# A change to a kernel

A Trainium2 kernel in raw Bass for eight cores. Each change is traced through the code before it is run; then its result is given, and at the end why.

## The inputs

From the reference program:

~~~python
D_MODEL = 1024
BATCH = 8
SEQ = 2048
DEPTH = 1
DEC_BATCH = 128
DEC_SEQ = 1
PAST_LEN = 16384
PAGE_SIZE = 128
PLE_DIM = 256
MIX_WIDTH = D_MODEL
GLA_HEADS = 4
GLA_WIDTH = MIX_WIDTH // 2
GLA_DV = GLA_WIDTH // GLA_HEADS
GLA_DK = GLA_DV // 2
GLA_RANK = 16
GLA_GATE_NORM = 16.0
GLA_CHUNK = 64
CONV_WIDTH = MIX_WIDTH - GLA_WIDTH
CONV_GROUPS = 8
CONV_K = 3
D_FF = ((8 * D_MODEL // 3 + 127) // 128) * 128
EPS = 1e-6
N_NORMS = 8
SPLIT_SIZES = (GLA_HEADS * GLA_DK, GLA_HEADS * GLA_DK, GLA_WIDTH, GLA_WIDTH, GLA_RANK, CONV_WIDTH, CONV_WIDTH, CONV_WIDTH)
IN_COLS = sum(SPLIT_SIZES)
kernel_name = "hymba_gla_shortconv_macaron_decoder_step"
def setup_inputs(seed: int = 0) -> dict:
    key = jax.random.key(seed)
    ks = jax.random.split(key, 24)
    nrm = lambda k, shape, scale: jax.random.normal(k, shape, jnp.float32) * scale
    D = D_MODEL
    return {
        "x_prompt": nrm(ks[0], (BATCH, SEQ, D), 1.0),
        "x_sample": nrm(ks[1], (DEC_BATCH, DEC_SEQ, D), 1.0),
        "state_gla": nrm(ks[2], (DEPTH, DEC_BATCH, GLA_HEADS, GLA_DK, GLA_DV), 1.0),
        "state_conv": nrm(ks[3], (DEPTH, DEC_BATCH, CONV_K - 1, CONV_WIDTH), 1.0),
        "p_prompt": nrm(ks[4], (DEPTH, BATCH, SEQ, PLE_DIM), 1.0),
        "p_sample": nrm(ks[5], (DEPTH, DEC_BATCH, DEC_SEQ, PLE_DIM), 1.0),
        "norm_g": 1.0 + nrm(ks[6], (DEPTH, N_NORMS, D), 0.05),
        "w_in": nrm(ks[7], (DEPTH, D, IN_COLS), D ** -0.5),
        "w_gate_up": nrm(ks[8], (DEPTH, GLA_RANK, GLA_HEADS * GLA_DK), GLA_RANK ** -0.5),
        "b_gate": nrm(ks[9], (DEPTH, GLA_HEADS * GLA_DK), 0.1),
        "gla_norm_g": 1.0 + nrm(ks[10], (DEPTH, GLA_DV), 0.05),
        "conv_w": nrm(ks[11], (DEPTH, CONV_K, CONV_WIDTH), CONV_K ** -0.5),
        "w_out": nrm(ks[12], (DEPTH, MIX_WIDTH, D), MIX_WIDTH ** -0.5),
        "ffn1_gate": nrm(ks[13], (DEPTH, D, D_FF), D ** -0.5),
        "ffn1_up": nrm(ks[14], (DEPTH, D, D_FF), D ** -0.5),
        "ffn1_down": nrm(ks[15], (DEPTH, D_FF, D), D_FF ** -0.5),
        "ffn2_gate": nrm(ks[16], (DEPTH, D, D_FF), D ** -0.5),
        "ffn2_up": nrm(ks[17], (DEPTH, D, D_FF), D ** -0.5),
        "ffn2_down": nrm(ks[18], (DEPTH, D_FF, D), D_FF ** -0.5),
        "w_ple_proj": nrm(ks[19], (DEPTH, PLE_DIM, D), PLE_DIM ** -0.5),
        "w_ple_gate": nrm(ks[20], (DEPTH, D, D), D ** -0.5),
    }
~~~

## The kernel

This version passes the check below. Parts that the changes do not touch are left out, as marked.

~~~python
import contextlib
import numpy as np
import concourse.bass as bass
import concourse.mybir as mybir
from concourse.bass_utils import run_bass_kernel_spmd
F32 = mybir.dt.float32
F32R = mybir.dt.float32r
AF = mybir.ActivationFunctionType
ALU = mybir.AluOpType
NCORES = 8
D = 1024
SEQ = 2048
NS = 16
DFF = 2816
NJ = DFF // 128
PLE = 256
EPS = 1e-6
NTOK = SEQ + NS
TILES = [344] * 6
AHEAD = 6.0
RUN = 20.0
NWS = 20
COMPUTE = ("pe", "act", "dve", "pool")
C_ID, C_MK, C_ONE, C_EPS = 0, 128, 256, 384
C_W = 392
C_OD, C_OV, C_UN, C_LN, C_NI = 0, 128, 256, 384, 512
CR_W = 640
class Ref:
    __slots__ = ("base", "lo", "hi", "ap")
    def __init__(self, base, lo, hi, ap):
        self.base, self.lo, self.hi, self.ap = base, lo, hi, ap
class Buf:
    def __init__(self, name, t, P, W):
        self.name, self.t, self.P, self.W = name, t, P, W
    def v(self, lo, hi, p0=0, p1=None, r=False, a=None, sl=None):
        p1 = self.P if p1 is None else p1
        ap = self.t[p0:p1, lo:hi]
        if r:
            ap = ap.bitcast(F32R)
        if a is not None:
            ap = ap.rearrange("p (a b) -> p a b", a=a)
            if sl is not None:
                ap = ap[:, :, sl[0]:sl[1]]
        return Ref(self.name, lo, hi, ap)
class Prog:
    def __init__(self, nc, stack):
        self.nc, self.stack = nc, stack
        self.streams = {e: [] for e in ("pe", "act", "dve", "pool", "sp")}
        self.seq = {e: 0 for e in COMPUTE}
        self.esem = {e: stack.enter_context(nc.semaphore("s_" + e)) for e in COMPUTE}
        self.dsem, self.dcount = {}, {}
        self.known = {e: {} for e in self.streams}
        self.recs = {}
# ... lines 54 to 56 left out
        self.free = {e: 0.0 for e in self.streams}
        self.link = 0.0
        self.table = None
    def sbuf(self, name, P, W):
        t = self.stack.enter_context(self.nc.sbuf_tensor("sb_" + name, [P, W], F32))
        return Buf(name, t, P, W)
    def psum(self, name):
        t = self.stack.enter_context(self.nc.psum_tensor("ps_" + name, [128, 512], F32))
        self.psum_names.add(name)
        return Buf(name, t, 128, 512)
    def _deps_read(self, r, deps, eng):
        ps = r.base in self.psum_names
        for rec in self.recs.get(r.base, []):
            if ps or (rec[0] < r.hi and r.lo < rec[1]):
                if rec[2] is not None:
                    deps.add(rec[2])
                if ps:
                    for k_, v_ in rec[3].items():
                        if not (k_[0] == "e" and k_[1] == eng):
                            deps.add((k_[0], k_[1], v_))
    def _deps_write(self, w, deps):
        ps = w.base in self.psum_names
        for rec in self.recs.get(w.base, []):
            if ps or (rec[0] < w.hi and w.lo < rec[1]):
                if rec[2] is not None:
                    deps.add(rec[2])
                for k_, v_ in rec[3].items():
                    deps.add((k_[0], k_[1], v_))
    def _reg_read(self, r, tok):
        covered = False
        for rec in self.recs.setdefault(r.base, []):
            if rec[0] < r.hi and r.lo < rec[1]:
                k_ = (tok[0], tok[1])
                rec[3][k_] = max(rec[3].get(k_, 0), tok[2])
                covered = True
        if not covered:
            self.recs[r.base].append([r.lo, r.hi, None, {(tok[0], tok[1]): tok[2]}])
    def _reg_write(self, w, tok):
        lst = self.recs.setdefault(w.base, [])
        lst[:] = [rec for rec in lst if not (w.lo <= rec[0] and rec[1] <= w.hi)]
        lst.append([w.lo, w.hi, tok, {}])
    def ready(self, eng, reads, writes):
        deps = set()
        for r in reads:
            self._deps_read(r, deps, eng)
        for w in writes:
            self._deps_write(w, deps)
        return max([self.done.get(d, 0.0) for d in deps if not (d[0] == "e" and d[1] == eng == "pe")] + [0.0]) + 0.1
    def op(self, eng, fn, reads=(), writes=(), dma=None, ndma=1, is_output=False, dur=None, table=None):
        deps = set()
        for r in reads:
            self._deps_read(r, deps, eng)
        for w in writes:
            self._deps_write(w, deps)
        if dma is None:
            self.seq[eng] += 1
            tok = ("e", eng, self.seq[eng])
        else:
            if dma not in self.dsem:
                self.dsem[dma] = self.stack.enter_context(self.nc.semaphore("d_" + dma))
# ... lines 117 to 144 left out
        for key, val in need.items():
# ... lines 146 to 154 left out
    def finish_waits(self, eng="sp"):
        need = {}
        for d in self.out_tokens:
            key = (d[0], d[1])
            need[key] = max(need.get(key, 0), d[2])
        self.streams[eng].append((sorted(need.items()), None, None, 0))
    def emit(self, block):
        prog = self
        def sem(key):
            return prog.esem[key[1]] if key[0] == "e" else prog.dsem[key[1]]
        def run(engname, e):
            for waits, fn, tok, ndma in prog.streams[engname]:
                for key, val in waits:
                    e.wait_ge(sem(key), val)
                if fn is None:
                    continue
                res = fn(e)
                if tok[0] == "e":
                    ins = res[-1] if isinstance(res, (list, tuple)) else res
                    ins.then_inc(prog.esem[tok[1]], 1)
                else:
                    lst = res if isinstance(res, (list, tuple)) else [res]
                    assert len(lst) == ndma
                    for ins in lst:
                        ins.then_inc(prog.dsem[tok[1]], 16)
        @block.tensor
        def _(e):
            run("pe", e)
        @block.scalar
        def _(e):
            run("act", e)
        @block.vector
        def _(e):
            run("dve", e)
        @block.gpsimd
        def _(e):
            run("pool", e)
        @block.sync
        def _(e):
            run("sp", e)
class Tile:
    def __init__(self, idx, t0, n, ns):
        self.idx, self.t0, self.n, self.ns = idx, t0, n, ns
        self.npr = n - ns
        self.chunks = []
        lo = 0
# ... lines 201 to 204 left out
        o = {}
        o["om"] = 0
        o["E"] = 8 * n
        o["kt"] = 10 * n
# ... lines 209 to 211 left out
        o["sp"] = 18 * n
        o["kz"] = 16 * n + max(512 * len(self.chunks), 2 * n + 256 * len(self.chunks))
        o["p"] = 8 * n
        self.o = o
        self.words = max(NJ * n, o["kz"] + 512)
class Stream:
    def __init__(self, name, h, xn, W, rs, rq, sq, sb):
        self.name, self.h, self.xn, self.W, self.rs, self.rq, self.sq, self.sb = name, h, xn, W, rs, rq, sq, sb
        self.wi = 0
        self.rT = None
        self.tasks = []
        self.pin = None
        self.uc = None
        self.rel = 0
        self.nsq = 0
        self.work = 0.0
        self.end = 0.0
        self.stage = 0
def build_program():
    nc = bass.Bass("TRN2", target_bir_lowering=False)
    def din(name, shape):
        return nc.dram_tensor(name, list(shape), F32, kind="ExternalInput").ap()
    def dout(name, shape):
        return nc.dram_tensor(name, list(shape), F32, kind="ExternalOutput").ap()
# ... lines 236 to 256 left out
    y_d = dout("y", (D, NTOK))
    glap_d = dout("gla_p", (2, 128, 128))
    convp_d = dout("conv_p", (2, 512))
    glas_d = dout("gla_s", (2, 128, NS * 128))
    convs_d = dout("conv_s", (NS, 1024))
    tiles = []
    t0 = 0
    for i, n in enumerate(TILES):
        tiles.append(Tile(i, t0, n, NS if i == len(TILES) - 1 else 0))
        t0 += n
    assert t0 == NTOK
    NMAX = max(TILES)
    WMAX = max(t.words for t in tiles)
    with contextlib.ExitStack() as stack:
        P = Prog(nc, stack)
        cst = P.sbuf("cst", 128, C_W)
        csr = P.sbuf("csr", 128, CR_W)
        ngl = P.sbuf("ngl", 128, 64)
        nglh = P.sbuf("nglh", 128, 64)
        sm = P.sbuf("sm", 128, 16)
        wgu = P.sbuf("wgu", 16, 256)
        bgb = P.sbuf("bgb", 128, 256)
        wrs = P.sbuf("wrs", 128, 128)
        Sst = P.sbuf("Sst", 128, 256)
        Sr = [P.sbuf(f"Sr{i}", 128, 256) for i in range(2)]
        carry = P.sbuf("carry", 128, 8)
        tas = [P.sbuf(f"ta{i}", 128, 512) for i in range(3)]
        tbs = [P.sbuf(f"tb{i}", 128, 512) for i in range(2)]
        ucxs = [P.sbuf(f"ucx{i}", 128, NMAX + 2) for i in range(2)]
        vts = P.sbuf("vts", NS, 512)
        scb = P.sbuf("scb", 128, 4 * 2 * NS)
        cso = P.sbuf("cso", 128, 4 * 2 * NS)
        banks = [P.psum(f"bank{i}") for i in range(8)]
        streams = []
        for i, nm in enumerate("AB"):
            streams.append(Stream(nm, P.sbuf("h" + nm, 128, 8 * NMAX), P.sbuf("xn" + nm, 128, 8 * NMAX),
                                  P.sbuf("W" + nm, 128, WMAX), P.sbuf("rs" + nm, 128, NMAX), P.sbuf("rq" + nm, 128, NMAX),
                                  P.sbuf("sq" + nm, 128, max(4 * NMAX, 1024)), banks[i]))
        for s_ in streams:
            s_.rT = P.sbuf("rT" + s_.name, 128, 4)
            s_.uc = ucxs[streams.index(s_)]
        RW = nc.sbuf_bytes_remaining // 4 - 16
        RW -= RW % 8
        WR = P.sbuf("wring", 128, RW)
        block = stack.enter_context(nc.Block())
        rot = {"bank": 0, "ta": 0, "tb": 0, "am": 0, "oq": 0, "uc": 0}
        def ring(key, items):
            t = items[rot[key] % len(items)]
            rot[key] += 1
            return t
        held = set()
        cur = [streams[0]]
        last = {}
        def nb(hold=False):
            b = min((b_ for b_ in banks[2:] if b_.name not in held), key=lambda b_: (P.ready("pe", [], [b_.v(0, 512)]), last.get(b_.name, 0)))
            rot["bank"] += 1
            last[b.name] = rot["bank"]
            if hold:
                held.add(b.name)
            return b
        def hold():
            while 6 - len(held) < 2:
                yield None
            return nb(True)
        def drop(b):
            held.discard(b.name)
        def ta():
            return ring("ta", tas)
        def tb():
            return ring("tb", tbs)
        def dma_in(eng, name, dst, src):
            P.op(eng, lambda e: e.dma_start(out=dst.ap, in_=src), writes=[dst], dma=name)
        def dma_out(name, dst_ap, src):
            P.op("sp", lambda e: e.dma_start(out=dst_ap, in_=src.ap), reads=[src], dma=name, is_output=True)
        def mms(groups, cover, extra=()):
            def fn(e):
                for out, pairs, first, last in groups:
                    n_ = len(pairs)
                    for i, (a, b) in enumerate(pairs):
                        ins = e.matmul(out.ap, a.ap, b.ap, start=(first and i == 0), stop=(last and i == n_ - 1))
                return ins
            rd = list(extra)
            for g in groups:
                for a, b in g[1]:
                    rd += [a, b]
            us = sum(max(0.06 if a.ap.shape[-1] <= 16 else 0.111, (g[0].hi - g[0].lo) * 0.456e-3) for g in groups for a, b in g[1])
            P.op("pe", fn, reads=rd, writes=[cover], dur=us)
            cur[0].work += us
        def mm(out, pairs, first=True, last=True):
            mms([(out, pairs, first, last)], out)
        def transposes(items, cover):
            def fn(e):
                for out, in_, idn in items:
                    ins = e.transpose(out.ap, in_.ap, idn.ap)
                return ins
            rd = []
            for _, i, d in items:
                rd += [i, d]
            P.op("pe", fn, reads=rd, writes=[cover], dur=0.25 * len(items))
        def act(out, in_, func, bias=None, scale=None):
            kw, rd = {}, [in_]
            for k, v in (("bias", bias), ("scale", scale)):
                if v is not None:
                    kw[k] = v.ap if isinstance(v, Ref) else v
                    if isinstance(v, Ref):
                        rd.append(v)
            table = "silu" if func in (AF.Silu, AF.Tanh) else "ln" if func in (AF.Ln, AF.Exp) else None
            P.op("act", lambda e: e.activation(out=out.ap, in_=in_.ap, func=func, **kw), reads=rd, writes=[out], table=table)
        def tt(out, in0, in1, op, eng="dve"):
            P.op(eng, lambda e: e.tensor_tensor(out=out.ap, in0=in0.ap, in1=in1.ap, op=op), reads=[in0, in1], writes=[out])
        def stt(out, in0, scalar, in1, op0, op1):
            sc = scalar.ap if isinstance(scalar, Ref) else scalar
            rd = [in0, in1] + ([scalar] if isinstance(scalar, Ref) else [])
            P.op("dve", lambda e: e.scalar_tensor_tensor(out=out.ap, in0=in0.ap, scalar=sc, in1=in1.ap, op0=op0, op1=op1),
                 reads=rd, writes=[out])
        def ts(out, in0, s1, s2, op0, op1):
            P.op("dve", lambda e: e.tensor_scalar(out=out.ap, in0=in0.ap, scalar1=s1, scalar2=s2, op0=op0, op1=op1),
                 reads=[in0], writes=[out])
        def cp(out, in_, eng="dve"):
            if eng == "act":
                act(out, in_, AF.Copy)
            else:
                P.op(eng, lambda e: e.tensor_copy(out=out.ap, in_=in_.ap), reads=[in_], writes=[out])
        def memset(ref, val=0.0, eng="dve"):
            P.op(eng, lambda e: e.memset(ref.ap, val), writes=[ref])
        ident = lambda k=128: cst.v(C_ID, C_ID + k, 0, k)
# ... lines 383 to 385 left out
        gvec = lambda g, c, half=False: (nglh if half else ngl).v(g * 8 + c, g * 8 + c + 1)
        def halves(d, blk):
            return [(d, blk, 0, 1024), (d, blk, 1024, 2048)]
        def ffn_w(f):
            o = []
            for j in range(NJ):
                o += [(fA_d[f], j, 1024, 2048), (fA_d[f], j, 0, 1024)]
            return o + [(fB_d[f], mh, 0, 1408) for mh in range(16)]
# ... lines 394 to 406 left out
        def ple_w():
            o = []
            for m2 in range(4):
                o += halves(wpg_d, m2) + [(wpp_d, m2, 0, 512)]
            return o
# ... lines 412 to 417 left out
        def pump(limit=None):
            freed = min(s.rel for s in streams)
            while wst["issued"] < len(order):
                i = wst["issued"]
                if i - freed >= NWS or (limit is not None and i >= limit):
                    return
                d, blk, w0, w1 = order[i]
                words = w1 - w0
                lo = wst["pos"]
                if lo + words > RW:
                    lo = 0
                if any(place[k][0] < lo + words and lo < place[k][1] for k in range(freed, i)):
                    return
                place.append((lo, lo + words))
                wst["pos"] = lo + words
                wst["issued"] += 1
                dst = WR.v(lo, lo + words, r=True)
                src = d[blk * 128:(blk + 1) * 128, w0:w1]
                P.op("pool", (lambda o, s: lambda e: e.dma_start(out=o.ap, in_=s))(dst, src), reads=gate0 if i == 2 else (), writes=[dst],
                     dma=f"ws{i % NWS}")
        def get(S, d, blk, w0=0):
            i = S.wi
            assert order[i][0] is d and order[i][1] == blk and order[i][2] == w0, (i, blk)
            while True:
                pump()
                if i < wst["issued"]:
                    break
                yield None
            S.wi += 1
            base, top = place[i]
            w = lambda lo, hi: WR.v(base + lo, base + hi, r=True)
            w.all = WR.v(base, top)
            return w
        def release(S):
            S.rel = S.wi if S.pin is None else min(S.wi, S.pin)
            pump()
        def later(S, eng, reads, fn):
            S.tasks.append((eng, reads, fn))
        def run_task(S):
            eng, reads, fn = S.tasks.pop(0)
            fn()
        def drain(S):
            while S.tasks:
                run_task(S)
        def xall(S, n):
            return S.xn.v(0, 8 * n)
        def hv(S, c, n):
            return S.h.v(c * n, (c + 1) * n)
        def xv(S, c, n, r=True):
            return S.xn.v(c * n, (c + 1) * n, r=r)
        def wv_(S, T, name, lo, hi, p0=0, p1=128, r=True, **kw):
            return S.W.v(T.o[name] + lo, T.o[name] + hi, p0, p1, r=r, **kw)
        def two(ref, n):
            return Ref(ref.base, ref.lo, ref.hi, ref.ap.rearrange("p (a b) -> p a b", a=2))
        def both(ref, n):
            return Ref(ref.base, ref.lo, ref.hi, ref.ap.unsqueeze(1).to_broadcast([128, 2, n]))
        def pe(reads, writes=(), hot=False):
            return ("pe", reads, writes, hot)
        def other(eng, reads, writes=()):
            return (eng, reads, writes, True)
        def nsq(S, n, pair=False):
            if pair:
                S.nsq += S.nsq % 2
            k = S.nsq % 4
            S.nsq += 2 if pair else 1
            return S.sq.v(k * n, (k + (2 if pair else 1)) * n, r=True)
        def half_of(q, n, k):
            return Ref(q.base, q.lo + k * n, q.lo + (k + 1) * n, q.ap[:, k * n:(k + 1) * n])
        def stat(S, q, n, first, last):
            mm(S.sb.v(0, n), [(csr.v(C_OD, C_OD + 128, r=True), q)], first, last)
        def rsq(S, n, dst, eps):
            t = ta().v(0, n)
            act(t, S.sb.v(0, n), AF.Ln, bias=eps)
            act(dst.v(0, n), t, AF.Exp, scale=-0.5)
        def flush(S, n, pend, seen, total, keep=0):
            while len(pend) > keep:
                q = pend.pop(0)
                stat(S, q, n, seen[0] == 0, seen[0] == total - 1)
                seen[0] += 1
        def boundary(S, T, pend, seen, total, gpre, eps):
            n = T.n
            if pend:
                yield pe(pend, hot=True)
                flush(S, n, pend, seen, total)
            rsq(S, n, S.rq, eps)
            nxt, cnt = [], [0]
            def add_pair(c):
                u = S.xn.v(c * n, (c + 2) * n, r=True)
                un = S.xn.v(c * n, (c + 2) * n)
                hp = S.h.v(c * n, (c + 2) * n)
                yield other("dve", [S.rq.v(0, n), un], [hp])
                tt(two(u, n), two(un, n), both(S.rq.v(0, n), n), ALU.mult)
                tt(hp, hp, un, ALU.add)
            yield from add_pair(0)
            for c in range(0, 8, 2):
                if c < 6:
                    yield from add_pair(c + 2)
                hp = S.h.v(c * n, (c + 2) * n)
                yield other("act", [hp])
                q = nsq(S, n, True)
                act(q, hp, AF.Square)
                for k in range(2):
                    act(xv(S, c + k, n), hv(S, c + k, n), AF.Identity, scale=gvec(gpre, c + k))
                nxt += [half_of(q, n, 0), half_of(q, n, 1)]
                if c >= 2:
                    yield pe(nxt[0:2], hot=True)
                    flush(S, n, nxt, cnt, 8, 2)
            yield pe(nxt, hot=True)
            flush(S, n, nxt, cnt, 8)
            rsq(S, n, S.rs, eps1)
        def evac(S, T, m, bank, g, half, pend):
            n = T.n
            q = nsq(S, n)
            act(q, bank.v(0, n), AF.Square)
            act(xv(S, m, n), bank.v(0, n), AF.Identity, scale=gvec(g, m, half))
            pend.append(q)
        def unit(S, w, n, lo, bank, hold=True):
            yield pe([xall(S, n), w.all], [bank.v(0, n)])
            mm(bank.v(0, n), [(w(lo + k * 128, lo + (k + 1) * 128), xv(S, k, n)) for k in range(8)])
        def enter_stage(S, n, products):
            S.stage += 1
            S.end = S.work + products * n * 0.456e-3
        def ffn(S, T, f, gpost, gnext):
            n = T.n
            hid = lambda j: S.W.v(j * n, (j + 1) * n, r=True)
            enter_stage(S, n, 16 * NJ + 176)
            for j in range(NJ):
                w = yield from get(S, fA_d[f], j, 1024)
                bu_ = yield from hold()
                yield from unit(S, w, n, 0, bu_)
                release(S)
                w = yield from get(S, fA_d[f], j, 0)
                bg_ = yield from hold()
                yield from unit(S, w, n, 0, bg_)
                release(S)
                def gated(j=j, bu_=bu_, bg_=bg_):
                    t = ta().v(0, n)
                    tt(t, bg_.v(0, n), S.rs.v(0, n), ALU.mult)
                    act(t, t, AF.Silu)
                    tt(hid(j), bu_.v(0, n), t, ALU.mult)
                    drop(bu_)
                    drop(bg_)
                later(S, "dve", [bg_.v(0, n), S.rs.v(0, n)], gated)
            pend, seen = [], [0]
            drain(S)
            for m in range(8):
                bk = yield from hold()
                for half in range(2):
                    if half:
                        drain(S)
                    w = yield from get(S, fB_d[f], 2 * m + half)
                    yield pe([S.W.v(half * 11 * n, (half + 1) * 11 * n), w.all] + (pend if half else []), [bk.v(0, n)])
# ... lines 570 to 574 left out
                def out(m=m, bk=bk):
                    evac(S, T, m, bk, gpost, True, pend)
                    drop(bk)
                    if m == 4:
                        t = ta().v(0, n)
                        act(t, S.rs.v(0, n), AF.Ln)
                        q = nsq(S, n)
                        act(q, t, AF.Exp, scale=-2.0, bias=lneps)
                        pend.append(q)
# ... lines 584 to 608 left out
        def conv_chunk(S, T, c):
            for k in range(3):
                yield from conv_unit(S, T, c, k)
# ... lines 612 to 633 left out
        def gla_norm(bo, w, osq_ref, eng="act"):
            bq = nb()
            mm(bq.v(0, w), [(csr.v(C_OV, C_OV + 128, r=True), osq_ref)])
            tl = ta().v(0, w)
            act(tl, bq.v(0, w), AF.Ln, bias=eps1)
            rsh = tb().v(0, w)
            act(rsh, tl, AF.Exp, scale=-0.5)
            t2 = ta()
            stt(t2.v(0, w), bo.v(0, w), sm.v(0, 1), rsh, ALU.mult, ALU.mult)
            return t2
        def mixer(S, T):
# ... lines 645 to 647 left out
            enter_stage(S, n, 256)
            secs = [(lo, hi, False) for lo, hi in T.chunks] + ([(npr, n, True)] if ns else [])
            for hh in range(2):
                q0 = 64 * (1 - hh)
# ... lines 652 to 655 left out
            mm(bk.v(0, n, 0, 16), [(wrs.v(c * 16, (c + 1) * 16, r=True), xv(S, c, n)) for c in range(8)])
            yield other("dve", [bk.v(0, n), S.rs.v(0, n)])
            tt(W.v(o["kz"], o["kz"] + n, 0, 16, r=True), bk.v(0, n, 0, 16), S.rs.v(0, n, 0, 16), ALU.mult)
            drop(bk)
            tt(S.rq.v(0, n), S.rs.v(0, n), S.rs.v(0, n), ALU.mult)
            for i in range(4):
                w = yield from get(S, wg_d, i // 2, (i % 2) * 1024)
                bk = yield from hold()
                yield from unit(S, w, n, 0, bk)
                release(S)
                def out(i=i, bk=bk):
                    t = ta().v(0, n)
                    tt(t, bk.v(0, n), S.rs.v(0, n), ALU.mult)
                    act(wv_(S, T, "om", i * n, (i + 1) * n), t, AF.Silu)
                    drop(bk)
                later(S, "dve", [bk.v(0, n), S.rs.v(0, n)], out)
            drain(S)
            bt = yield from hold()
            yield pe([S.rs.v(0, n), W.v(o["kz"], o["kz"] + n)], [bt.v(0, 512)])
            transposes([(bt.v(k * 128, (k + 1) * 128, 0, hi - lo), S.rs.v(lo, hi), ident()) for k, (lo, hi, smp) in enumerate(secs)],
                       bt.v(0, 512))
            for k, (lo, hi, smp) in enumerate(secs):
                cp(S.rT.v(k, k + 1, 0, hi - lo), bt.v(k * 128, k * 128 + 1, 0, hi - lo))
            drop(bt)
            sps = []
            for k, (lo, hi, smp) in enumerate(secs):
                c = hi - lo
                bk = nb()
                mm(bk.v(0, 256, 0, c), [(W.v(o["kz"] + lo, o["kz"] + hi, 0, 16, r=True), wgu.v(0, 256, r=True))])
                t = ta()
                tt(t.v(0, 256, 0, c), bk.v(0, 256, 0, c), bgb.v(0, 256, 0, c), ALU.add)
                act(t.v(0, 256, 0, c), t.v(0, 256, 0, c), AF.Exp, scale=-1.0)
# ... lines 688 to 737 left out
            def vrow(k, lo_, hi_, c):
                if secs[k][2]:
                    return vts.v(lo_, hi_, 0, c, r=True)
                return wv_(S, T, "vt", k * 512 + lo_, k * 512 + hi_, 0, c)
# ... lines 742 to 754 left out
            def kz_build(lo, hi):
                c = hi - lo
                bt = nb()
                transposes([(bt.v(pp * 128, (pp + 1) * 128, 0, c), wv_(S, T, "kt", pp * n + lo, pp * n + hi, r=False), ident()) for pp in range(2)],
                           bt.v(0, 256))
                dst = W.t[0:c, o["kz"]:o["kz"] + 512].bitcast(F32R).rearrange("p (a q d) -> p a q d", a=2, q=4)[:, :, 0:4:3, :]
                src = bt.t[0:c, 0:256].rearrange("p (a q d) -> p a q d", a=2, q=2)
                P.op("act", lambda e: e.activation(out=dst, in_=src, func=AF.Copy), reads=[bt.v(0, 256)],
                     writes=[W.v(o["kz"], o["kz"] + 512)])
# ... lines 764 to 838 left out
            def piece():
                for v in sg:
                    if v == "unit":
                        return True
                    yield v
                return False
# ... lines 845 to 890 left out
                def out(m=m, bk=bk):
                    evac(S, T, m, bk, 3, False, pend)
                    drop(bk)
# ... lines 894 to 896 left out
        def sample_gla(S, T, sgs, kz_build):
# ... lines 898 to 903 left out
            G = 2
            ng = NS // G
            def spread(g):
                for b in range(G):
                    lo = (g % 2) * 1024 + b * 512
                    act(S.xn.v(lo, lo + 512, 0, NS, r=True), vts.v(0, 512, 0, NS), AF.Copy, scale=cst.v(C_ID + g * G + b, C_ID + g * G + b + 1, 0, NS))
            def decay(g, pp):
                lo = (g % 4) * 256
                sg = sgs[pp * 2 + g // 4](lo, lo + 256)
                sn = Ref(sg.base, sg.lo, sg.hi, WR.t[:, sg.lo:sg.hi])
                ab = W.t[:, o["E"] + pp * n + npr + g * G:o["E"] + pp * n + npr + g * G + G].unsqueeze(2).to_broadcast([128, G, 128])
                P.op("dve", lambda e: e.tensor_tensor(out=sg.ap.rearrange("p (a b) -> p a b", a=G), in0=sn.ap.rearrange("p (a b) -> p a b", a=G), in1=ab, op=ALU.mult),
                     reads=[sn, W.v(o["E"], o["E"] + 2 * n)], writes=[sg])
                return sg, sn
            spread(0)
            for g in range(ng):
# ... lines 920 to 923 left out
                for pp in range(2):
# ... lines 925 to 934 left out
                    mm(bk.v(0, 256), prs)
                    yield other("dve", [bk.v(0, 256)])
                    tt(sg, sn, bk.v(0, 256), ALU.add)
                    drop(bk)
                    new.append((sg, sn))
                yield "unit"
                for pp in range(2):
                    sg, sn = new[pp]
                    yield pe([sn])
                    groups = []
                    for b in range(G):
                        bb = g * G + b
                        q2 = Ref(W.name, o["qtz"], o["qtz"] + 4 * n,
                                 W.t[:, o["qtz"]:o["qtz"] + 4 * n].bitcast(F32R).rearrange("p (a b) -> p a b", a=4)[:, 2 * pp:2 * pp + 2, npr + bb])
                        col = (pp * NS + bb) * 2
                        groups.append((bo.v(col, col + 2), [(WR.v(sg.lo + b * 128, sg.lo + (b + 1) * 128, r=True), q2)], True, True))
                    mms(groups, bo.v(0, 64))
                    dma_out("o_glas%d%d" % (pp, g % 2), glas_d[pp, :, g * 256:(g + 1) * 256], sn)
            S.pin = None
            oq = S.xn.v(0, 64, r=True)
            yield other("act", [bo.v(0, 64)], [oq])
            act(oq, bo.v(0, 64), AF.Square)
            yield "unit"
            yield pe([oq])
            t2 = gla_norm(bo, 64, oq)
            for hd in range(4):
                pp, hh = hd // 2, hd % 2
                src = t2.t[:, 0:64].rearrange("p (a b c) -> p a b c", a=2, b=NS)[:, pp, :, hh]
                P.op("dve", (lambda a_, b_, c_: lambda e: e.tensor_tensor(out=a_, in0=b_, in1=c_, op=ALU.mult))(
                    W.t[:, hd * n + npr:(hd + 1) * n].bitcast(F32R), W.t[:, hd * n + npr:(hd + 1) * n], src),
                    reads=[W.v(hd * n + npr, (hd + 1) * n), t2.v(0, 64)], writes=[W.v(hd * n + npr, (hd + 1) * n)])
        def load_p(S, T):
            for k2 in range(2):
                dma_in("pool", "pin%d%s" % (k2, S.name), wv_(S, T, "p", k2 * T.n, (k2 + 1) * T.n), p_d[k2 * 128:(k2 + 1) * 128, T.t0:T.t0 + T.n])
        stage_x = tbs + ucxs
        def x_src(T, c):
            return x_d[c * 128:(c + 1) * 128, T.t0:T.t0 + T.n]
        def load_h(S, T, c):
            dma_in("sp", "hin%d%s" % (c, S.name), hv(S, c, T.n), x_src(T, c))
        def load_s(T, c):
            t = stage_x[c % 4]
            dma_in("sp", "xs_" + t.name, t.v(0, T.n), x_src(T, c))
        def enter_chunk(S, T, c, nxt):
            n = T.n
            xr = stage_x[c % 4].v(0, n)
            act(xv(S, c, n), xr, AF.Identity, scale=gvec(0, c))
            q = nsq(S, n)
            act(q, xr, AF.Square)
            nxt.append(q)
            if c + 4 < 8:
                load_s(T, c + 4)
# ... lines 986 to 1001 left out
        def turn(S, T, pend, seen, N):
            n = T.n
            nxt, cnt = [], [0]
            yield pe(pend, hot=True)
            flush(S, n, pend, seen, 8)
            rsq(S, n, S.rq, eps4)
            if N is not None and owner[0] is not S:
                while owner[0] is not None:
                    yield None
                owner[0] = S
                for c in range(4):
                    load_s(N, c)
            for c in range(8):
                if N is not None:
                    yield other("act", [stage_x[c % 4].v(0, n)], [xv(S, c, n)])
                    enter_chunk(S, N, c, nxt)
                    if c >= 1:
                        yield pe([nxt[0]], hot=True)
                        flush(S, n, nxt, cnt, 8, 1)
                omr = lambda r: S.W.v(c * n, (c + 1) * n, r=r)
                yield other("dve", [S.rq.v(0, n), omr(False)])
                stt(omr(True), omr(False), gvec(7, c), S.rq.v(0, n), ALU.mult, ALU.mult)
                tt(hv(S, c, n), hv(S, c, n), omr(False), ALU.add)
                dma_out("oy%d%s" % (c, S.name), y_d[c * 128:(c + 1) * 128, T.t0:T.t0 + n], hv(S, c, n))
            if N is not None:
                owner[0] = None
                yield pe(nxt, hot=True)
                flush(S, n, nxt, cnt, 8)
                rsq(S, n, S.rs, eps1)
                for c in range(8):
                    load_h(S, N, c)
        def ple(S, T, N):
            n = T.n
            enter_stage(S, n, 80)
            pend, seen = [], [0]
            for m in range(8):
                if N is not None and owner[0] is None:
                    owner[0] = S
                    for c in range(4):
                        load_s(N, c)
                if m % 2 == 0:
                    ws = []
                    for q in range(2):
                        w = yield from get(S, wpg_d, m // 2, q * 1024)
                        ws.append(w)
                    wp_ = yield from get(S, wpp_d, m // 2)
                q = m % 2
                bg_ = yield from hold()
                bp_ = yield from hold()
                yield from unit(S, ws[q], n, 0, bg_)
                flush(S, n, pend, seen, 8, 2)
                yield pe([wp_.all, wv_(S, T, "p", 0, 2 * n)], [bp_.v(0, n)])
                mm(bp_.v(0, n), [(wp_((q * 2 + k) * 128, (q * 2 + k + 1) * 128), wv_(S, T, "p", k * n, (k + 1) * n)) for k in range(2)])
                if q == 1:
                    release(S)
                def out(m=m, bg_=bg_, bp_=bp_):
                    t = ta().v(0, n)
                    tt(t, bg_.v(0, n), S.rs.v(0, n), ALU.mult)
                    act(t, t, AF.Tanh, scale=0.5)
                    omr = lambda r: S.W.v(m * n, (m + 1) * n, r=r)
                    stt(omr(True), t, 1.0, bp_.v(0, n), ALU.add, ALU.mult)
                    drop(bg_)
                    drop(bp_)
                    sqr = nsq(S, n)
                    act(sqr, omr(False), AF.Square)
                    pend.append(sqr)
                later(S, "dve", [bg_.v(0, n), bp_.v(0, n), S.rs.v(0, n)], out)
            drain(S)
            yield from turn(S, T, pend, seen, N)
        def stream_prog(S, mine):
            yield from enter(S, mine[0])
            for k, T in enumerate(mine):
                yield from ffn(S, T, 0, 1, 2)
                yield from mixer(S, T)
                yield from ffn(S, T, 1, 5, 6)
                load_p(S, T)
                yield from ple(S, T, mine[k + 1] if k + 1 < len(mine) else None)
        dma_in("sp", "c_ngl", ngl.v(0, 64), ngl_d[:, :])
        for c in range(8):
            load_h(streams[0], tiles[0], c)
        dma_in("sp", "c_cst", cst.v(0, C_W), cst_d[:, :])
        dma_in("pool", "c_csr", csr.v(0, CR_W, r=True), csr_d[:, :])
# ... lines 1084 to 1092 left out
        asks = [None, None]
        alive = [True, True]
        def step(k):
            cur[0] = streams[k]
            try:
                asks[k] = next(progs[k])
            except StopIteration:
                alive[k] = False
                asks[k] = None
                streams[k].rel = len(order)
                pump()
        steps = 0
        while any(alive):
            for k in range(2):
                if alive[k] and asks[k] is None:
                    step(k)
            now = P.free["pe"]
            best = None
            for k in range(2):
                S = streams[k]
                if S.tasks:
                    eng, rd, fn = S.tasks[0]
                    r = max(P.ready(eng, rd, []), P.free[eng] - 0.3)
                    rank = (0, 0, r) if r <= now + 0.2 else (1, r, k)
                    if best is None or rank < best[0]:
                        best = (rank, k + 2)
                if not alive[k] or asks[k] is None or len(S.tasks) > 2:
                    continue
                eng, rd, wr, hot = asks[k]
                r = P.ready(eng, rd, wr)
                if eng != "pe":
                    r = max(r, P.free[eng] - 0.3)
                if r <= now + (0.2 if eng != "pe" else 0.0):
                    lead = streams[0].work - streams[1].work
                    if streams[0].stage != streams[1].stage:
                        want = k == 1
                    else:
                        want = (k == 0) == (lead < AHEAD or streams[0].end - streams[0].work < RUN)
                    rank = (0, 0 if eng != "pe" else 1 if hot else 2 if want else 3, r)
                else:
                    rank = (1, r, k)
                if best is None or rank < best[0]:
                    best = (rank, k)
            if best is None:
                steps += 1
                assert steps < 100000, "both streams wait"
                continue
            if best[1] > 1:
                run_task(streams[best[1] - 2])
                continue
            step(best[1])
            if steps == 0 and streams[0].wi == 1:
                steps = 1
                dma_in("sp", "c_sm", sm.v(0, 16), sm_d[:, :])
                dma_in("sp", "c_bg", bgb.v(0, 256), bg_d[:, :])
                dma_in("sp", "c_sc", scb.v(0, 4 * 2 * NS), sc_d[:, :])
                dma_in("pool", "c_wgu", wgu.v(0, 256, r=True), wgu_d[:, :])
                dma_in("pool", "c_wr", wrs.v(0, 128, r=True), wr_d[:, :])
        assert all(s.wi == len(order) for s in streams)
        P.finish_waits("sp")
        P.emit(block)
    return nc
def _chunks_km(w, cols):
    K = w.shape[0] // 128
    return np.ascontiguousarray(w[:, cols].reshape(K, 128, len(cols)).transpose(1, 0, 2))
def _prep_shared(inp):
    f32 = np.float32
# ... lines 1160 to 1196 left out
    def pair(w, c0a, c0b):
        return np.concatenate([_chunks_km(w, ar(c0a, c0a + 128)), _chunks_km(w, ar(c0b, c0b + 128))], axis=1).reshape(128, 2048)
    CB, CC, CH = 1552, 2064, 2576
# ... lines 1200 to 1210 left out
_NC_CACHE = {}
def kernel(**inputs):
# ... lines 1213 to 1227 left out
    R = res.results
# ... lines 1229 to 1237 left out
~~~

## The check

Each version is built for the chip and then run in the instruction-level simulator with its race detector on. The run must end, and the outputs must be finite and agree with the reference within bounds. A version can fail by a data race, a semaphore race, a deadlock, NaN or inf, wrong values, a read of memory that it has not written, or a refusal by the build. The simulator fills memory that was never written with NaN and refuses most reads of bytes that still belong to an earlier tile. The race detector takes semaphore waits and drains, with what follows from them, as order. Queue order serves between TensorE's matmuls and transposes, except in the row-tile case below; on another engine it does not order a compute instruction's write after an earlier compute instruction's read, whatever the distance. It also counts as data races, when nothing orders them, two engines on one PSUM bank and 32-partition quadrant, reads included; two matmuls from different row tiles of one tiling mode into one bank and quadrant; and two Pool instructions in which different Q7 cores both read or both write the same 16 partitions, the cores being counted from each operand's start partition. A wait on an engine's compute instruction covers its earlier compute instructions. Most reads of SBUF or PSUM bytes last written under another tensor's name are refused, padding included.

## Change 1, to the kernel above

~~~diff
--- before.py
+++ after.py
@@ -19,6 +19,8 @@
 TILES = [344] * 6
 AHEAD = 6.0
 RUN = 20.0
+URGE = 2.0
+DEEP = 2.5
 NWS = 20
 COMPUTE = ("pe", "act", "dve", "pool")
 C_ID, C_MK, C_ONE, C_EPS = 0, 128, 256, 384
@@ -82,19 +84,29 @@
                     deps.add(rec[2])
                 for k_, v_ in rec[3].items():
                     deps.add((k_[0], k_[1], v_))
+    def _split(self, base, lo, hi):
+        out = []
+        for rec in self.recs.setdefault(base, []):
+            cuts = [rec[0]] + [x for x in (lo, hi) if rec[0] < x < rec[1]] + [rec[1]]
+            for p, q in zip(cuts[:-1], cuts[1:]):
+                out.append([p, q, rec[2], dict(rec[3])])
+        self.recs[base] = out
+        return out
     def _reg_read(self, r, tok):
-        covered = False
-        for rec in self.recs.setdefault(r.base, []):
+        k_ = (tok[0], tok[1])
+        at = r.lo
+        for rec in sorted(self._split(r.base, r.lo, r.hi), key=lambda x: x[0]):
             if rec[0] < r.hi and r.lo < rec[1]:
-                k_ = (tok[0], tok[1])
                 rec[3][k_] = max(rec[3].get(k_, 0), tok[2])
-                covered = True
-        if not covered:
-            self.recs[r.base].append([r.lo, r.hi, None, {(tok[0], tok[1]): tok[2]}])
+                if rec[0] > at:
+                    self.recs[r.base].append([at, rec[0], None, {k_: tok[2]}])
+                at = max(at, rec[1])
+        if at < r.hi:
+            self.recs[r.base].append([at, r.hi, None, {k_: tok[2]}])
     def _reg_write(self, w, tok):
-        lst = self.recs.setdefault(w.base, [])
-        lst[:] = [rec for rec in lst if not (w.lo <= rec[0] and rec[1] <= w.hi)]
+        lst = [rec for rec in self._split(w.base, w.lo, w.hi) if not (w.lo <= rec[0] and rec[1] <= w.hi)]
         lst.append([w.lo, w.hi, tok, {}])
+        self.recs[w.base] = lst
     def ready(self, eng, reads, writes):
         deps = set()
         for r in reads:
@@ -220,6 +232,9 @@
         self.wi = 0
         self.rT = None
         self.tasks = []
+        self.lazy = []
+        self.tg = None
+        self.ntg = 0
         self.pin = None
         self.uc = None
         self.rel = 0
@@ -280,7 +295,7 @@
         Sst = P.sbuf("Sst", 128, 256)
         Sr = [P.sbuf(f"Sr{i}", 128, 256) for i in range(2)]
         carry = P.sbuf("carry", 128, 8)
-        tas = [P.sbuf(f"ta{i}", 128, 512) for i in range(3)]
+        tas = [P.sbuf(f"ta{i}", 128, 512) for i in range(2)]
         tbs = [P.sbuf(f"tb{i}", 128, 512) for i in range(2)]
         ucxs = [P.sbuf(f"ucx{i}", 128, NMAX + 2) for i in range(2)]
         vts = P.sbuf("vts", NS, 512)
@@ -294,6 +309,7 @@
                                   P.sbuf("sq" + nm, 128, max(4 * NMAX, 1024)), banks[i]))
         for s_ in streams:
             s_.rT = P.sbuf("rT" + s_.name, 128, 4)
+            s_.tg = [P.sbuf("tg%d" % i + s_.name, 128, NMAX) for i in range(2)]
             s_.uc = ucxs[streams.index(s_)]
         RW = nc.sbuf_bytes_remaining // 4 - 16
         RW -= RW % 8
@@ -451,10 +467,13 @@
         def release(S):
             S.rel = S.wi if S.pin is None else min(S.wi, S.pin)
             pump()
-        def later(S, eng, reads, fn):
-            S.tasks.append((eng, reads, fn))
+        def later(S, eng, reads, fn, urge=0.0):
+            S.tasks.append((eng, reads, fn, urge))
         def run_task(S):
-            eng, reads, fn = S.tasks.pop(0)
+            eng, reads, fn, urge = S.tasks.pop(0)
+            fn()
+        def run_lazy(S):
+            eng, reads, fn, urge = S.lazy.pop(0)
             fn()
         def drain(S):
             while S.tasks:
@@ -473,8 +492,11 @@
             return Ref(ref.base, ref.lo, ref.hi, ref.ap.unsqueeze(1).to_broadcast([128, 2, n]))
         def pe(reads, writes=(), hot=False):
             return ("pe", reads, writes, hot)
-        def other(eng, reads, writes=()):
-            return (eng, reads, writes, True)
+        def other(eng, reads, writes=(), urge=0.0):
+            return (eng, reads, writes, urge)
+        def tgate(S, n):
+            S.ntg += 1
+            return S.tg[S.ntg % 2].v(0, n)
         def nsq(S, n, pair=False):
             if pair:
                 S.nsq += S.nsq % 2
@@ -501,19 +523,21 @@
                 flush(S, n, pend, seen, total)
             rsq(S, n, S.rq, eps)
             nxt, cnt = [], [0]
+            added = [False] * 8
             def add_pair(c):
                 u = S.xn.v(c * n, (c + 2) * n, r=True)
                 un = S.xn.v(c * n, (c + 2) * n)
                 hp = S.h.v(c * n, (c + 2) * n)
-                yield other("dve", [S.rq.v(0, n), un], [hp])
                 tt(two(u, n), two(un, n), both(S.rq.v(0, n), n), ALU.mult)
                 tt(hp, hp, un, ALU.add)
-            yield from add_pair(0)
+                added[c] = True
             for c in range(0, 8, 2):
-                if c < 6:
-                    yield from add_pair(c + 2)
+                later(S, "dve", [S.rq.v(0, n), S.xn.v(c * n, (c + 2) * n)], (lambda c_: lambda: add_pair(c_))(c), URGE)
+            for c in range(0, 8, 2):
+                while not added[c]:
+                    yield None
                 hp = S.h.v(c * n, (c + 2) * n)
-                yield other("act", [hp])
+                yield other("act", [hp], (), URGE)
                 q = nsq(S, n, True)
                 act(q, hp, AF.Square)
                 for k in range(2):
@@ -550,14 +574,18 @@
                 bg_ = yield from hold()
                 yield from unit(S, w, n, 0, bg_)
                 release(S)
-                def gated(j=j, bu_=bu_, bg_=bg_):
-                    t = ta().v(0, n)
+                t = tgate(S, n)
+                def gate(bg_=bg_, t=t):
                     tt(t, bg_.v(0, n), S.rs.v(0, n), ALU.mult)
                     act(t, t, AF.Silu)
+                    drop(bg_)
+                def gated(j=j, bu_=bu_, t=t):
+                    while S.lazy:
+                        run_lazy(S)
                     tt(hid(j), bu_.v(0, n), t, ALU.mult)
                     drop(bu_)
-                    drop(bg_)
-                later(S, "dve", [bg_.v(0, n), S.rs.v(0, n)], gated)
+                later(S, "dve", [bg_.v(0, n), S.rs.v(0, n)], gate)
+                later(S, "dve", [bu_.v(0, n), t], gated)
             pend, seen = [], [0]
             drain(S)
             for m in range(8):
@@ -664,7 +692,7 @@
                 yield from unit(S, w, n, 0, bk)
                 release(S)
                 def out(i=i, bk=bk):
-                    t = ta().v(0, n)
+                    t = tgate(S, n)
                     tt(t, bk.v(0, n), S.rs.v(0, n), ALU.mult)
                     act(wv_(S, T, "om", i * n, (i + 1) * n), t, AF.Silu)
                     drop(bk)
@@ -949,7 +977,7 @@
                         col = (pp * NS + bb) * 2
                         groups.append((bo.v(col, col + 2), [(WR.v(sg.lo + b * 128, sg.lo + (b + 1) * 128, r=True), q2)], True, True))
                     mms(groups, bo.v(0, 64))
-                    dma_out("o_glas%d%d" % (pp, g % 2), glas_d[pp, :, g * 256:(g + 1) * 256], sn)
+                    dma_out("o_glas%d_%d" % (pp, g), glas_d[pp, :, g * 256:(g + 1) * 256], sn)
             S.pin = None
             oq = S.xn.v(0, 64, r=True)
             yield other("act", [bo.v(0, 64)], [oq])
@@ -1018,18 +1046,22 @@
                     if c >= 1:
                         yield pe([nxt[0]], hot=True)
                         flush(S, n, nxt, cnt, 8, 1)
-                omr = lambda r: S.W.v(c * n, (c + 1) * n, r=r)
-                yield other("dve", [S.rq.v(0, n), omr(False)])
-                stt(omr(True), omr(False), gvec(7, c), S.rq.v(0, n), ALU.mult, ALU.mult)
-                tt(hv(S, c, n), hv(S, c, n), omr(False), ALU.add)
-                dma_out("oy%d%s" % (c, S.name), y_d[c * 128:(c + 1) * 128, T.t0:T.t0 + n], hv(S, c, n))
+                def leave(c=c):
+                    om = S.W.v(c * n, (c + 1) * n)
+                    stt(S.W.v(c * n, (c + 1) * n, r=True), om, gvec(7, c), S.rq.v(0, n), ALU.mult, ALU.mult)
+                    tt(hv(S, c, n), hv(S, c, n), om, ALU.add)
+                    dma_out("oy%d%s" % (c, S.name), y_d[c * 128:(c + 1) * 128, T.t0:T.t0 + n], hv(S, c, n))
+                    if N is not None:
+                        load_h(S, N, c)
+                S.lazy.append(("dve", [S.rq.v(0, n), S.W.v(c * n, (c + 1) * n)], leave, -URGE))
             if N is not None:
                 owner[0] = None
                 yield pe(nxt, hot=True)
                 flush(S, n, nxt, cnt, 8)
                 rsq(S, n, S.rs, eps1)
-                for c in range(8):
-                    load_h(S, N, c)
+            else:
+                while S.lazy:
+                    yield None
         def ple(S, T, N):
             n = T.n
             enter_stage(S, n, 80)
@@ -1054,18 +1086,20 @@
                 mm(bp_.v(0, n), [(wp_((q * 2 + k) * 128, (q * 2 + k + 1) * 128), wv_(S, T, "p", k * n, (k + 1) * n)) for k in range(2)])
                 if q == 1:
                     release(S)
-                def out(m=m, bg_=bg_, bp_=bp_):
-                    t = ta().v(0, n)
+                t = tgate(S, n)
+                def gate(bg_=bg_, t=t):
                     tt(t, bg_.v(0, n), S.rs.v(0, n), ALU.mult)
                     act(t, t, AF.Tanh, scale=0.5)
+                    drop(bg_)
+                def out(m=m, bp_=bp_, t=t):
                     omr = lambda r: S.W.v(m * n, (m + 1) * n, r=r)
                     stt(omr(True), t, 1.0, bp_.v(0, n), ALU.add, ALU.mult)
-                    drop(bg_)
                     drop(bp_)
                     sqr = nsq(S, n)
                     act(sqr, omr(False), AF.Square)
                     pend.append(sqr)
-                later(S, "dve", [bg_.v(0, n), bp_.v(0, n), S.rs.v(0, n)], out)
+                later(S, "dve", [bg_.v(0, n), S.rs.v(0, n)], gate)
+                later(S, "dve", [bp_.v(0, n), t], out)
             drain(S)
             yield from turn(S, T, pend, seen, N)
         def stream_prog(S, mine):
@@ -1110,25 +1144,26 @@
             best = None
             for k in range(2):
                 S = streams[k]
-                if S.tasks:
-                    eng, rd, fn = S.tasks[0]
-                    r = max(P.ready(eng, rd, []), P.free[eng] - 0.3)
-                    rank = (0, 0, r) if r <= now + 0.2 else (1, r, k)
-                    if best is None or rank < best[0]:
-                        best = (rank, k + 2)
-                if not alive[k] or asks[k] is None or len(S.tasks) > 2:
+                for queue, code in ((S.tasks, 2), (S.lazy, 4)):
+                    if queue:
+                        eng, rd, fn, urge = queue[0]
+                        r = max(P.ready(eng, rd, []), P.free[eng] - (DEEP if urge > 0 else 0.3))
+                        rank = (0, 0, r - urge) if r <= now + 0.2 else (1, r - urge, k)
+                        if best is None or rank < best[0]:
+                            best = (rank, k + code)
+                if not alive[k] or asks[k] is None or len(S.tasks) > 4:
                     continue
                 eng, rd, wr, hot = asks[k]
                 r = P.ready(eng, rd, wr)
                 if eng != "pe":
-                    r = max(r, P.free[eng] - 0.3)
+                    r = max(r, P.free[eng] - (DEEP if hot > 0 else 0.3))
                 if r <= now + (0.2 if eng != "pe" else 0.0):
                     lead = streams[0].work - streams[1].work
                     if streams[0].stage != streams[1].stage:
                         want = k == 1
                     else:
                         want = (k == 0) == (lead < AHEAD or streams[0].end - streams[0].work < RUN)
-                    rank = (0, 0 if eng != "pe" else 1 if hot else 2 if want else 3, r)
+                    rank = (0, 0, r - hot) if eng != "pe" else (0, 1 if hot else 2 if want else 3, r)
                 else:
                     rank = (1, r, k)
                 if best is None or rank < best[0]:
@@ -1138,7 +1173,7 @@
                 assert steps < 100000, "both streams wait"
                 continue
             if best[1] > 1:
-                run_task(streams[best[1] - 2])
+                (run_task if best[1] < 4 else run_lazy)(streams[best[1] % 2])
                 continue
             step(best[1])
             if steps == 0 and streams[0].wi == 1:
~~~

### Trace

1. The hunks, in order.
- `URGE`, `DEEP`: ranking constants.
- `_split`, `_reg_read`, `_reg_write`: records in `recs` are cut at access edges.
- `Stream`: `lazy`, `tg`, `ntg`.
- `tas`: three buffers become two.
- `tg0`, `tg1` per stream, `[128, NMAX]`.
- `later`, `run_task`, `run_lazy`: an `urge` field and a second queue.
- `other` returns `urge`; `tgate` alternates the two `tg` buffers.
- `boundary`: `add_pair` becomes a queued task on `xn`, `h`, `rq`.
- `ffn`: `gated` splits into `gate` and `gated`; `t` is chosen at queue time; banks `bu_`, `bg_`.
- Mixer `out`: `tgate` at run time.
- `o_glas`: one semaphore per `(pp, g)`.
- `turn`: `leave` goes to `S.lazy`, with `load_h`; touches `W`, `h`, `rq`, `y_d`.
- `ple`: `out` splits into `gate` and `out`; banks `bg_`, `bp_`.
- Scheduler: two queues, `len(S.tasks) > 4`.

2. What can break. `op` derives waits from the order of `P.op` calls. A wrong call order gives wrong values with every wait in place; a lost record gives a race. The middle of `op` is left out.

3. Tracker. Does a cut lose a dependency? A write of [0,688) followed by a write of [344,688) leaves [0,344) with the old writer and readers, through `dict(rec[3])`. In `_reg_read`, `sorted` copies the list while sharing the records, so appends to `self.recs[r.base]` do not disturb the loop; gaps get reader records through `at`. For PSUM, a removed record was first collected by `_deps_write`, which takes every record when `ps`, so the new writer waits on it. Records stay disjoint and cover all bytes touched.

4. Does finer tracking expose accesses whose declared range is narrower than the real one? `two` and `both` keep `lo`, `hi`; `decay` declares the whole `E` range; `q2` declares `4 * n`, but `mms` adds it through `rd += [a, b]`. The printed ranges cover the accesses. Those in `step_a`, `step_c`, `step_d` and `conv_unit` are left out.

5. `tgate` in `ffn`. Chunk j takes `tg[(j+1)%2]` for an even starting `ntg`: j=0 `tg1`, j=1 `tg0`, j=2 `tg1`. Is `tg1` rewritten by `gate(2)` before `gated(0)` reads it? The queue is `pop(0)`: gate0, gated0, gate1, gated1, gate2. `gated(0)` is emitted first, and the `tt(t, ...)` of `gate(2)` picks up its read record. At j=21 the same holds. First access of any `tg` is that `tt` write of [0,344), under its own name. `ple` has the same order: gate(m), out(m). The mixer `out` writes and reads `t` inside one task, after the `drain(S)` of `ffn`.

6. A rank uses `P.ready(eng, rd, [])` on `t` before `gate` is emitted? Only `queue[0]` is ranked, and in a rank readiness sets only the order of the `P.op` calls; `op` then derives the waits from that order.

7. Banks. `drop(bg_)` follows the last emitted read of `bg_`; `drop(bu_)` follows its read. `hold` needs `6 - len(held) >= 2`, so right after a `hold` at most five are held and `nb()` finds one free. Can both streams starve? Banks held by queued tasks return because tasks are ranked even when `asks[k]` is `None`. Banks held outside tasks: in `ffn`, `bu_` is held while waiting for `bg_`; in `ple`, `bg_` while waiting for `bp_`. One each from two streams makes two held, four free. The mixer's holdings are partly left out and not altered by the diff.

8. The limit `len(S.tasks) > 4`. `boundary` queues four tasks on an emptied queue; 4 is not above 4. The generator yields `None` until `added[c]`, and the main loop steps it each round while a task is chosen. No stall follows.

9. `boundary` order. `rsq(S, n, S.rq, eps)` is emitted before the tasks are queued. For c=0 the acts write `xn` chunks 0, 1 only after `added[0]`; `add_pair(2)` touches [688,1376), disjoint. By c=6 all four have run, so `rq` has no pending reader when the function ends. The lines calling `boundary` are left out; `pend` must be complete by then, which this diff does not alter.

10. Lazy `leave`: who writes `W[c*n:(c+1)*n]` next? The next tile's `hid(0)`, in `gated`, which opens with `while S.lazy: run_lazy(S)`. All eight leaves are emitted before that write. `gate(0)` touches `tg`, `rs` and a bank only. `load_p` and the mixer come later.

11. Who writes `rq` next? The printed writers are `boundary` and the mixer, both after `gated(0)` of the first `ffn`. `rsq(S, n, S.rs, eps1)` in `turn` writes `rs`, which `leave` does not read. `n` and `T` in the closure are those of `turn`'s own call; `c` is bound by default.

12. `h`. In `leave`: `tt` writes chunk c, `dma_out` reads it, `load_h` writes it. `_deps_write` collects the store's token from `rec[3]`, so the load waits on semaphore `oy<c><S>`; queue position on SP is not relied on. The first reader of the new `h` is `add_pair` in the next `boundary`. Each `oy` and `hin` semaphore has one transfer in flight: the next store follows a `tt` that follows the load. Earlier stores in `turn` moved with their waits; none was removed.

13. Last tile, `N is None`. `while S.lazy: yield None` keeps the stream alive until the leaves run; code 4 or 5 gives `best[1] % 2` = k, and codes 2, 3 likewise. All `y` stores precede `finish_waits`.

14. SP order. A load waiting on a store blocks SP, but every wait names a token emitted earlier, so no cycle forms.

15. `tas` cut to two. Does a live `ta` buffer get handed out again? `gla_norm` takes `tl` (slot a), then `t2` (slot b); `tl` is dead after `rsh`. In `sample_gla` the four readers of `t2` follow with no `yield`. `rsq`, the `m == 4` block and the printed `sps` lines use the buffer at once. A buffer held across a `yield` would now survive one other allocation instead of two, while the most frequent takers moved to `tg`. Such uses could lie in left-out code, such as `conv_unit`, `conv_tail` and the `step_*` functions.

16. Semaphores. `o_glas` goes from 4 to 2×8 = 16. Printed total: 4 engines, 20 `ws`, 16 `hin`, 16 `oy`, 4 `xs_`, 4 `pin`, 16 `o_glas`, about ten constants: about 90 plus a few left out. The Trainium skill, "Trainium Kernel Development and Optimization", gives 256 per core. Each new one serves one store.

17. Space. Added 4×344×4 = 5504 bytes, removed 2048: net 3456 bytes per partition, taken from `RW`, which is sized from `sbuf_bytes_remaining`. The ring shrinks by 864 words. `pump` refuses overlap with unfreed slots, so the danger is the `"both streams wait"` assertion, chiefly under `S.pin`. The size of `RW` and the pinned span cannot be formed from the printed lines.

18. Operands. New `tt` and `stt` calls read at most one PSUM input on DVE: `bg_` with `rs`, `bu_` with `t`, `bp_` with `t`. `leave` keeps the float32r output view and plain input.

19. Weighing. No printed line yields a certain fault. Possible ones, all in unprinted code: a `ta` buffer reused across a `yield` (wrong values), an under-declared range exposed by finer records (race), a ring too small (build stall). The riskiest new access is the deferred read of `W` and `rq` in `leave`, closed by `while S.lazy: run_lazy(S)` ahead of `tt(hid(j), ...)`. The version is expected to pass.

Verdict before the run: it passes the check (chance of passing: 72 in 100).

### Result

The version passed the check.

## Why change 1 passed

A near version failed with a semaphore race:

~~~text
SemaphoreRace: SP (I-18330) increments semaphore 172:d_o_glas00 from 32 to 48 and is not ordered after Pool (I-17858)'s wait for it >= 32, which can be met by SP (I-18314) (incremented it to 16), SP (I-18322) (incremented it to 32) and also by SP (I-18322) (incremented it to 32) and this update: on hardware the wait may pass after either.
~~~

From that version to this one:

~~~diff
--- before.py
+++ after.py
@@ -978,5 +978,5 @@
                         groups.append((bo.v(col, col + 2), [(WR.v(sg.lo + b * 128, sg.lo + (b + 1) * 128, r=True), q2)], True, True))
                     mms(groups, bo.v(0, 64))
-                    dma_out("o_glas%d%d" % (pp, g % 2), glas_d[pp, :, g * 256:(g + 1) * 256], sn)
+                    dma_out("o_glas%d_%d" % (pp, g), glas_d[pp, :, g * 256:(g + 1) * 256], sn)
             S.pin = None
             oq = S.xn.v(0, 64, r=True)
~~~

The weak place is the reuse of ring words that an `o_glas` store reads. In the near version, `"o_glas%d%d" % (pp, g % 2)` puts four stores (g = 0, 2, 4, 6, total 64) on `o_glas00`. The message shows Pool (I-17858) waiting for 32, with SP (I-18330) raising the count to 48 unordered with that wait. The waiter is likely a `pump` load into `WR` over a state slot, since `sgs[pp * 2 + g // 4]` holds only g = 0 and g = 2 of that semaphore.

The rule comes from the message, and the Trainium skill, "DMA: Bandwidth & Descriptors", agrees. When two DMAs in flight share a semaphore, the later one's increments can fill a wait before the earlier one has finished.

`"o_glas%d_%d" % (pp, g)` gives each of the 2×8 = 16 stores its own semaphore, so a wait for 16 can be met by that store alone.

The `g % 2` line also stood in the earlier passing kernel. What protected it is not printed. Likely the uncut records and a ring larger by 864 words made the reload wait for the full 64 (not run). The pass settles nothing about the chip.

The trace in hindsight. Step 10 (`while S.lazy` ahead of `hid(j)`) and step 16 ("Each new one serves one store") carried the result. Step 16 treated the rename as a budget question, though, and steps 4 and 19 never considered a wait on a partial count.

Step 11 is false in "The printed writers are `boundary` and the mixer": `turn` also writes `rq`, through `rsq(S, n, S.rq, eps4)`. That write precedes the queuing of the leaves, so the conclusion stands.

Steps 2, 4, 7, 8, 9, 15 and 17 rested on left-out lines. For this schedule the pass settles three doubts: `ta` reuse, under-declared ranges and the ring shrunk by 864 words.

To carry over. When a change refines dependency records or shifts ring placement, list every DMA semaphore that serves several transfers. Check whether any wait can name a count below the total while a later transfer on that semaphore is ordered neither after the wait nor after the increments that the wait counts.
